# A change to a kernel

A Trainium2 kernel in raw Bass. Each change is traced through the code before it is run; then its result is given, and at the end why.

## The inputs

From the reference program:

~~~python
D_MODEL = 1024
BATCH = 1
SEQ = 2048
DEPTH = 1
CTX_LEN = 256
GRID_W = 64
EXPAND = 2
MIX_WIDTH = EXPAND * D_MODEL
HGRN_WIDTH = MIX_WIDTH // 2
FOURIER_WIDTH = MIX_WIDTH - HGRN_WIDTH
HGRN_HEAD_DIM = 128
HGRN_HEADS = HGRN_WIDTH // HGRN_HEAD_DIM
FOURIER_GROUPS = 4
FOURIER_GROUP_DIM = FOURIER_WIDTH // FOURIER_GROUPS
IN_WIDTH = 5 * HGRN_WIDTH + 2 * FOURIER_WIDTH
CHUNK = 32
POS_BASE = 10000.0
EPS = 1e-6
F_MIN = 1e-6
kernel_name = "hybrid_hgrn2_fnet_prefix"
F32 = jnp.float32
_drawn_inputs = setup_inputs
def setup_inputs(seed: int = 0) -> dict:
    key = jax.random.key(seed)
    ks = jax.random.split(key, 14)
    d = D_MODEL
    nrm = lambda k, s: jax.random.normal(k, s, dtype=F32)
    return {
        "x": nrm(ks[0], (BATCH, SEQ, d)),
        "c": nrm(ks[1], (BATCH, d)),
        "ctx": nrm(ks[2], (BATCH, CTX_LEN, d)),
        "c_ctx": nrm(ks[3], (d,)),
        "norm_w": 1.0 + 0.02 * nrm(ks[4], (DEPTH, d)),
        "w_ada": 0.5 * d ** -0.5 * nrm(ks[5], (DEPTH, d, 3 * d)),
        "b_ada": 0.01 * nrm(ks[6], (DEPTH, 3 * d)),
        "w_in": d ** -0.5 * nrm(ks[7], (DEPTH, d, IN_WIDTH)),
        "lower_bounds": 1.0 + 0.1 * nrm(ks[8], (2, DEPTH, HGRN_WIDTH)),
        "hgrn_norm_w": 1.0 + 0.02 * nrm(ks[9], (DEPTH, HGRN_WIDTH)),
        "w_fourier": FOURIER_GROUP_DIM ** -0.5 * nrm(ks[10], (DEPTH, FOURIER_GROUPS, FOURIER_GROUP_DIM, FOURIER_GROUP_DIM)),
        "b_fourier": 0.01 * nrm(ks[11], (DEPTH, FOURIER_WIDTH)),
        "w_out": MIX_WIDTH ** -0.5 * nrm(ks[12], (DEPTH, MIX_WIDTH, d)),
        "final_norm_w": 1.0 + 0.02 * nrm(ks[13], (d,)),
    }
def setup_inputs(seed=0):
    import zlib
    import numpy as np
    out = dict(_drawn_inputs(seed))
    spreads = {}
    factors = {'ctx': 51.148,
     'c_ctx': 64.0,
     'norm_w': 8.0,
     'b_ada': 8.0,
     'hgrn_norm_w': 27.864,
     'b_fourier': 51.017,
     'final_norm_w': 7.815}
    for name, (base, spread) in spreads.items():
        noise = np.random.default_rng([zlib.crc32(name.encode()), seed]).standard_normal(out[name].shape)
        drawn = base * np.exp(spread * noise) if base else spread * noise
        out[name] = __import__('jax').numpy.asarray(drawn.astype(out[name].dtype))
    for name, factor in factors.items():
        out[name] = (out[name] * factor).astype(out[name].dtype)
    return out
~~~

## The kernel

This version passes the check below. Parts that the changes do not touch are left out, as marked.

~~~python
from contextlib import ExitStack
from dataclasses import dataclass
import concourse.bass as bass
import numpy as np
from concourse import mybir
from concourse.alu_op_type import AluOpType as ALU
F32 = mybir.dt.float32
F32R = mybir.dt.float32r
U8 = mybir.dt.uint8
ACT = mybir.ActivationFunctionType
AX = mybir.AxisListType
P = 128
D = 1024
SEQ = 2048
CTX = 256
GRID_W = 64
KT = D // P
HEADS = 8
# ... lines 19 to 25 left out
NG = SEQ // GRP
# ... lines 27 to 31 left out
def mm3(nc, out, st_hi, st_lo, mv_hi, mv_lo, start, stop):
    nc.tensor.matmul(out, st_hi, mv_hi, start=start, stop=False)
    nc.tensor.matmul(out, st_hi, mv_lo, start=False, stop=False)
    return nc.tensor.matmul(out, st_lo, mv_hi, start=False, stop=stop)
def mm3_by_columns(nc, out, st_hi, st_lo, mv_hi, mv_lo, stop):
    n = out.shape[-1]
    for st, mv in ((st_hi, mv_hi), (st_hi, mv_lo), (st_lo, mv_hi)):
        for cols in (slice(0, n // 2), slice(n // 2, n)):
            last = nc.tensor.matmul(out[:, cols], st, mv[:, cols], start=False, stop=stop and st is st_lo and cols.stop == n)
    return last
# ... lines 42 to 46 left out
class Room:
# ... lines 48 to 53 left out
    def clear(self, pool, but=()):
# ... lines 55 to 60 left out
    def at(self, name, shape, offset, dt=F32):
        return self.nc.alloc_sbuf_tensor_at(f"{self.stage}_{name}", shape, dt, offset=offset)
    def slab(self, name, size):
        self.sb(name, [P, size], U8)
# ... lines 65 to 80 left out
W = 256
H_GROUP = KT * GRP * 4
N_BLOCKS = HG // W
KB = 1024
WORK = 78 * KB
HALF_LINE = 64
@dataclass
class Handover:
# ... lines 89 to 99 left out
    stored: list
# ... lines 101 to 107 left out
    all_stored: int
def front(nc, block, r, work, spare, bank, x_rows, ctx_rows, w_ada, w_in, conds, b_ada, b_ada_cols, norm_w_cols, bounds_cols, row_codes, col_code, masks_in,
          ident, masks, one_minus_lb, h_base, h_hi, h_lo, states, value_rows, tokens, waves_even, waves_odd, waves_mid, middle, middle_col, pair_stored, mid_here, pieces, gate_row):
    H = D // 2
    CT = CTX // P
    NB = N_BLOCKS
    HC = KT * CTX * 4
    VALUE_BLOCK = (0, 1, 5, 14)
    BLOCK_V3, BLOCK_F, BLOCK_Q = 6, 12, 13
    HOME = (0, 1, 0, 0, 0, 0, 1, 1, 1, 1, 1, 1, 0, 1, 0)
# ... lines 118 to 124 left out
    FIRST_FILL = WAVE_FILL + (EVENS + ODDS) * FG
    UNITS = 3 * NG
    LAST_FILL = FIRST_FILL + UNITS
    WAVE_STORE = 3 * KT
    FIRST_STORE = WAVE_STORE + (EVENS + ODDS) * FG
    LAST_STORE = FIRST_STORE + UNITS
    WAVE_BANKS = (0, 1, 2, 3, 5, 6, 7)
    def wave_bank(n_fill):
        return bank[WAVE_BANKS[(n_fill - WAVE_FILL) % len(WAVE_BANKS)]]
    def fill_of(n, f):
        return LAST_FILL + f if n == NB - 1 and f < KT else FILLS.index((n, f))
    def store_of(n, f):
        return LAST_STORE + f if n == NB - 1 else KT * n + f
# ... lines 138 to 144 stand in the diff
    lo = [r.at("lo0", [P, KT, W], work + 16384, F32R), r.at("lo1", [P, KT, W], work + 36864, F32R)]
    out = [r.at(f"out{i}", [P, 2, W], work + 24576 + 2048 * i) for i in range(2)]
    rows_sc = r.at("rows_sc", [P, GRP], work + 24576)
    stage0 = [r.at(f"stage{b}", [P, D], work + 28672 + 4096 * b) for b in range(4)]
    TMP = 3
    tmp = [r.at(f"tmp{i}", [P, GRP], work + 45056 + 2048 * i) for i in range(TMP)]
    col = r.at("col", [P, H], work + 51200)
    junk = r.at("junk", [P, D], work + 53248)
    v_ctx = r.at("v_ctx", [P, CT, HG], work + 45056)
    key = r.at("key", [P, 2, CTX], work + 53248)
    gate = r.at("gate", [P, 2, CTX], work + 55296)
    key_t = r.at("key_t", [P, 2, CT, P], work + 57344)
    state = r.at("state", [P, 2, P], work + 59392)
    little = work + 76 * KB
    w_raw = [r.at(f"w_raw{i}", [P, FG, 2 * P], at) for i, at in enumerate((spare, spare + 4 * KB, work + 60 * KB, work + 64 * KB))]
    w_fold, w_low = ([r.at(f"{n}{k}", [P, FG, P], work + (30 + 4 * k) * KB, dt) for k in range(KT)] for n, dt in (("w_fold", F32), ("w_low", F32R)))
    w_high = [r.at(f"w_high{k}", [P, FG, P], work + (28 + 4 * k) * KB, F32R) for k in range(KT)]
    w_odd = [r.at(f"w_odd{k}", [P, FG, P], work + 2 * k * KB) for k in range(KT)]
    w_mid = r.at("w_mid", [P, KT, 2 * FG], spare + 11712, F32R)
    even_at, odd_at = ([work + at * KB + HALF_LINE for at in places] for places in ((68, 72, 16, 20), (68, 72, 60, 64)))
    token_hi = [[r.at(f"token_hi{o}{i}", [P, GRP], at, F32R) for i, at in enumerate(places)] for o, places in enumerate((even_at, odd_at))]
    token_raw, token_lo = ([[r.at(f"{n}{o}{i}", [P, GRP], at + 2 * KB, dt) for i, at in enumerate(places)]
                            for o, places in enumerate((even_at, odd_at))] for n, dt in (("token_raw", F32), ("token_lo", F32R)))
# ... lines 168 to 177 left out
    w_mod = [r.at(f"w_mod{k}", [P, 2 * D], h_base + at * H_GROUP + k % 2 * 8 * KB) for k, at in enumerate((1, 1, NG + 1, NG + 1, 2, 2, NG + 2, NG + 2))]
    stage1 = [r.at(f"stage1{b}", [P, D], h_base + 3 * H_GROUP + 4096 * b) for b in range(4)]
    stage2 = [r.at(f"stage2{b}", [P, D], h_base + (NG + 3) * H_GROUP + 4096 * b) for b in range(4)]
    stage_c = [r.at(f"stage_c{b}", [P, D], hc_base + HC + 4096 * b) for b in range(CT)]
    row0 = [r.at(f"row0{b}", [P, H], h_base + 2048 * b) for b in range(4)]
    row2 = [r.at(f"row2{b}", [P, H], hc_base + 2048 * b) for b in range(4)]
# ... lines 184 to 189 left out
    lb_in, lb_exp, lb_inv, lb = (r.at(n, [P, 2, HEADS], little + 480 + 64 * i) for i, n in enumerate(("lb_in", "lb_exp", "lb_inv", "lb")))
# ... lines 191 to 203 left out
    stored = [r.sem(f"stored{i}") for i in range(2)]
# ... lines 205 to 234 left out
    def slot(s):
# ... lines 236 to 273 left out
    def _(sp):
# ... lines 275 to 287 left out
        def load_forget(h, p):
            wait_count(sp, lo_done, p)
            for d, c in enumerate((COL_ZF, COL_ZB)):
# ... lines 291 to 307 left out
        def load_tokens(s):
# ... lines 309 to 314 left out
            sp.dma_start(slot(s)[1][:, 0:n], tokens[odd][k * P:(k + 1) * P, at:at + n]).then_inc(token_here[s % 4], DMA)
# ... lines 316 to 374 left out
    def _(v):
# ... lines 376 to 384 left out
        def split_rows(g):
            for k in range(KT):
                e = g * KT + k
                v.wait_ge(modulated, e + 1)
                nc.vector.tensor_copy(h_hi[g][:, k, :], tmp[e % TMP][:]).then_inc(split_hi, 1)
                v.wait_ge(split_hi, e + 1)
                nc.vector.tensor_tensor(h_lo[g][:, k, :], tmp[e % TMP][:], h_hi[g][:, k, :].bitcast(F32),
# ... lines 392 to 401 left out
        def split_block(p, landed, size=W):
            b = HOME[p]
            v.wait_ge(w_here, landed * DMA)
            nc.vector.tensor_copy(hi[b][:, :, 0:size], raw[:, :, 0:size]).then_inc(hi_done, 1)
            v.wait_ge(hi_done, p + 1)
            nc.vector.tensor_tensor(lo[b][:, :, 0:size], raw[:, :, 0:size], hi[b][:, :, 0:size].bitcast(F32),
                                    ALU.subtract).then_inc(lo_done, 1)
        def weigh(h):
# ... lines 410 to 412 left out
            for d in range(2):
                last = nc.vector.tensor_scalar(key[:, d, :], key[:, d, :], one_minus_lb[:, d, h:h + 1], None, ALU.mult)
# ... lines 415 to 430 left out
        def pair_tokens(i):
# ... lines 432 to 434 left out
            nc.vector.tensor_tensor(here[b][:], h_hi[g][:, k, :].bitcast(F32), h_lo[g][:, k, :].bitcast(F32), ALU.add)
            if g:
                nc.vector.tensor_tensor(there[:, GRP:GRP + 1], h_hi[3][:, k, 0:1].bitcast(F32), h_lo[3][:, k, 0:1].bitcast(F32), ALU.add)
            nc.vector.tensor_tensor(there[:, 0:GRP], h_hi[3 - g][:, k, :].bitcast(F32), h_lo[3 - g][:, k, :].bitcast(F32),
# ... lines 439 to 467 left out
        def tokens_low(s):
            odd, j, k = step_of(s)
            high, whole, low = slot(s)
            n = loaded_columns(s)
            v.wait_ge(token_high_done, s + 1)
            if not odd and n < EVEN_N:
                nc.vector.tensor_copy(high[:, n:EVEN_N], h_hi[2][:, k, 0:EVEN_N - n])
                nc.vector.tensor_copy(low[:, n:EVEN_N], h_lo[2][:, k, 0:EVEN_N - n])
# ... lines 476 to 488 left out
        nc.vector.tensor_scalar(one_minus_lb[:], lb_inv[:], -1.0, 1.0, ALU.mult, ALU.add).then_inc(lb_done, 1)
# ... lines 490 to 589 left out
    def _(act):
# ... lines 591 to 617 left out
        def evacuate_rows(n, f):
# ... lines 619 to 621 left out
            wait_count(act, stored[o], n_store // 2 * DMA)
# ... lines 623 to 628 left out
            act.dma_start(token_rows[:, 2 * f:2 * f + 2, n * W:(n + 1) * W], out[o][:]).then_inc(stored[o], DMA)
# ... lines 630 to 641 left out
        def tokens_high(s):
            n = loaded_columns(s)
            act.wait_ge(token_here[s % 4], (s // 4 + 1) * DMA)
            nc.scalar.activation(slot(s)[0][:, 0:n], slot(s)[1][:, 0:n], ACT.Copy).then_inc(token_high_done, 1)
# ... lines 646 to 655 left out
        def evacuate_wave(turn, group):
# ... lines 657 to 663 left out
            act.wait_ge(stored[o], n_store // 2 * DMA)
            nc.scalar.activation(flat, wave_bank(n_fill)[:, 0:size], ACT.Copy).then_inc(evacuated, 1)
            act.wait_ge(evacuated, n_fill + 1)
            act.dma_start(rows_out[group * P:(group + 1) * P, j * size:(j + 1) * size], flat).then_inc(stored[o], DMA)
        def evacuate_first(name, unit):
            n_fill, n_store = FIRST_FILL + unit, FIRST_STORE + unit
            o, group = n_store % 2, unit % NG
            act.wait_ge(product, n_fill + 1)
            act.wait_ge(stored[o], n_store // 2 * DMA)
# ... lines 673 to 675 left out
            act.dma_start(pieces[name][0:P, group * GRP:(group + 1) * GRP], flat).then_inc(stored[o], DMA)
# ... lines 677 to 699 left out
        act.dma_start(masks[:], masks_in).then_inc(masks_in_sem, DMA)
# ... lines 701 to 779 left out
        for group in range(FG):
            evacuate_wave(EVENS + ODDS - 1, group)
        for unit in range(NG):
            evacuate_first("key_f", unit)
        for unit in range(NG, 2 * NG):
            evacuate_first("key_b", unit)
            if unit == NG:
                mid_rows_high()
        for unit in range(2 * NG, 3 * NG):
            evacuate_first("query", unit)
# ... lines 790 to 792 left out
    def _(pe):
# ... lines 794 to 813 left out
        def rows_fill(n, f, p):
# ... lines 815 to 819 left out
            for u in range(2):
                t = 2 * f + u
                at = slice(t % TPG * P, (t % TPG + 1) * P) if f < KT else slice(u * P, (u + 1) * P)
                a_hi, a_lo = (h_hi[t // TPG], h_lo[t // TPG]) if f < KT else (hc_hi, hc_lo)
                for k in range(KT):
                    last = mm3(nc, bank[n_fill % 4][:, u * W:(u + 1) * W], a_hi[:, k, at], a_lo[:, k, at],
                               hi[b][:, k, :], lo[b][:, k, :], k == 0, k == KT - 1)
            last.then_inc(product, 1)
        def first_values(g):
# ... lines 829 to 832 left out
            for k in range(KT):
                pe.wait_ge(split_done, g * KT + k + 1)
                for f in (2 * g, 2 * g + 1):
                    for u in range(2):
                        at = slice((f % 2 * 2 + u) * P, (f % 2 * 2 + u + 1) * P)
                        last = mm3(nc, bank[f % 2 * 2 + u][:, 0:W], h_hi[g][:, k, at], h_lo[g][:, k, at],
                                   hi[b][:, k, :], lo[b][:, k, :], k == 0, k == KT - 1)
# ... lines 840 to 843 left out
        def context_forget(h):
# ... lines 845 to 848 left out
            for d in range(2):
                for k in range(KT):
                    last = mm3(nc, ps_z[:, d, :], hi[b][:, k, d * P:(d + 1) * P], lo[b][:, k, d * P:(d + 1) * P],
# ... lines 852 to 877 left out
        def first_unit(p, at, unit):
            b, n_fill, group = HOME[p], FIRST_FILL + unit, unit % NG
            if unit % NG == 0:
                pe.wait_ge(lo_done, p + 1)
            pe.wait_ge(evacuated, n_fill - 3)
            for k in range(KT):
                operands = (bank[n_fill % 4][:], hi[b][:, k, at:at + P], lo[b][:, k, at:at + P], h_hi[group][:, k, :], h_lo[group][:, k, :])
                if k and unit >= 2 * NG:
                    last = mm3_by_columns(nc, *operands, k == KT - 1)
                else:
                    last = mm3(nc, *operands, k == 0, k == KT - 1)
            last.then_inc(product, 1)
        def wave_step(s):
            odd, j, k = step_of(s)
            size = ODD_N if odd else EVEN_N
            high, whole, low = slot(s)
# ... lines 894 to 897 left out
            for group in range(FG):
                n_fill = WAVE_FILL + FG * turn + group
                if k == 0:
                    pe.wait_ge(evacuated, n_fill - (3 if turn == 0 else len(WAVE_BANKS) - 1))
                    if turn == 1 and group == 0:
                        pe.wait_ge(key_t_copied, HEADS)
                        pe.wait_ge(s_copied, HEADS)
                done = mm3(nc, wave_bank(n_fill)[:, 0:size], w_high[k][:, group, :], w_low[k][:, group, :], high[:, 0:size], low[:, 0:size],
                           k == 0, k == KT - 1)
                if k == KT - 1:
                    done.then_inc(product, 1)
            if not odd:
# ... lines 910 to 913 left out
                done = nc.tensor.matmul(ps_mid[0:FG, :], w_mid[:, k, 0:FG], low[:, 0:size], start=False, stop=k == KT - 1)
            if not odd or k < KT - 1:
                done.then_inc(step_done, 1)
# ... lines 917 to 981 left out
        for unit in range(NG):
            first_unit(BLOCK_F, 0, unit)
        residual_gate(0)
        for unit in range(NG, NG + 2):
            first_unit(BLOCK_F, P, unit)
        residual_gate(1)
        for unit in range(NG + 2, 2 * NG):
            first_unit(BLOCK_F, P, unit)
        for unit in range(2 * NG, 2 * NG + 3):
            first_unit(BLOCK_Q, 0, unit)
# ... lines 992 to 997 left out
    return Handover(z_done=z_done, sig_done=sig_done, key_t_copied=key_t_copied, s_done=s_done, s_copied=s_copied, s_out=s_out,
                    gate_row_done=gate_row_done, gate_added=gate_added, gate_out=gate_out, product=product, evacuated=evacuated,
                    stored=stored, masks_in=masks_in_sem, mid_here=mid_here, wave_fills=FIRST_FILL, first_fills=LAST_FILL, all_fills=LAST_FILL + KT,
                    keys_stored=(FIRST_STORE + 2 * NG) // 2 * DMA, queries_stored=(FIRST_STORE + UNITS) // 2 * DMA,
                    all_stored=(LAST_STORE + KT) // 2 * DMA)
BASE = 8
MID = BASE // 2
LEVELS = (BASE, 16, 32, 64)
MASKED = 3
def score_masks():
    s, t = np.arange(P)[:, None], np.arange(P)[None, :]
    masks = np.zeros((P, 2, MASKED, P), np.uint8)
    for d in range(2):
        a, b = (s, t) if d == 0 else (P - 1 - s, P - 1 - t)
        masks[:, d, 0] = (a // BASE == b // BASE) & (a <= b)
        masks[:, d, 1] = (b // BASE % 2 == 1) & (a // BASE == b // BASE - 1)
        masks[:, d, MASKED - 1] = a // 16 < b // 16
    return masks
# ... lines 1016 to 1032 left out
def heads(nc, block, r, front_room, work, spare, bank, handed, w_in, one_minus_lb, ident, masks, h_hi, h_lo, states, value_rows, scratch, o_rows):
    PROD, OPS, GATED, CHAIN, TOT = 8, 6, 7, 5, 5
    KEYS_T, INC, OUT = 6, 7, 8
    BANK_OF = (1, 2, 2, 2)
    PARTS = [slice(at, at + 32) for at in range(0, P, 32)]
    PIECE_SLOT = (0, 1, 0, 1, 0)
    PIECES_OF = [[(name, h + 1) for name in OF_NEXT] + [(name, h) for name in OF_THIS] for h in range(HEADS - 2)]
    PIECES_OF += [[(name, HEADS - 1) for name in OF_NEXT] + [("gate_f", HEADS - 2)],
                  [("gate_a", HEADS - 2)] + [(name, HEADS - 1) for name in OF_THIS]]
# ... lines 1042 to 1051 stand in the diff
    def tiles(n, offset):
        return r.at(n, [P, TPG, P], offset)
# ... lines 1054 to 1060 stand in the diff
    two_planes = lambda n, offset: r.at(n, [P, 2, GRP], offset)
    query_planes = [two_planes(f"query_planes{d}", PLANES_AT[d] + d * row) for d in range(2)]
    key_planes = [two_planes(f"key_planes{d}", PLANES_AT[d] + (1 - d) * row) for d in range(2)]
    query_far = [query_planes[d][:, d, :] for d in range(2)]
    key_far = [key_planes[d][:, 1 - d, :] for d in range(2)]
    query_turned = [query_planes[d][:, 1 - d, :] for d in range(2)]
    key_turned = [key_planes[d][:, d, :] for d in range(2)]
    value = [[tiles(f"value{d}{b}", at + d * row) for b, at in enumerate((VALUES, GATE_W + 4 * row))] for d in range(2)]
    gate = [piece(f"gate{d}", VALUES + (2 + d) * row) for d in range(2)]
    inverse = [piece(f"inverse{d}", VALUES + (4 + d) * row) for d in range(2)]
    first_half = [piece(f"first_half{d}", QUERY_W + (1 + d) * row) for d in range(2)]
# ... lines 1072 to 1078 stand in the diff
    by_tile = [b[:].rearrange("p (t n) -> p t n", n=P) for b in bank]
    ps = [[by_tile[6 + d], by_tile[d], by_tile[2 + d]] for d in range(2)]
    w_here = r.sem("w_here")
    hi_done, lo_done = r.sem("hi_done"), r.sem("lo_done")
    proj_done, proj_copied = r.sem("proj_done"), r.sem("proj_copied")
    proj_stored = [r.sem(f"proj_stored{b}") for b in range(2)]
# ... lines 1085 to 1131 left out
        at = 2 * GRP // BASE - 2 * GRP // b
        return total[d][:, at:at + GRP // b]
    def halves_at(h, g, slot):
        return sum(map(len, SLOTS_OF[h][:g])) + SLOTS_OF[h][g].index(slot) if slot in SLOTS_OF[h][g] else None
# ... lines 1136 to 1139 left out
    def outputs(pe, h, g):
        n, b = NG * h + g, g % 2
        for d in range(2):
            wait_count(pe, copied[d], MASKED * n + MASKED)
            wait_count(pe, chained[d], CHAIN * n + TPG)
            for t in range(TPG):
# ... lines 1146 to 1148 left out
                done = nc.tensor.matmul(ps[d][2][:, t, :], tile(query_far[d], t), state[d][:, before, :], start=g < NG // 2, stop=True)
            done.then_inc(product[d], 1)
    def rows_out(act, h, g):
        n = NG * h + g
        for d in range(2):
            wait_count(act, product[d], PROD * n + OUT)
            wait_count(act, o_stored[d], n * DMA)
            if n == 0:
                for sem in handed.stored:
                    act.wait_ge(sem, handed.all_stored)
# ... lines 1159 to 1176 left out
    def _(pool):
        def turn(h, first=0):
            for j, (name, head) in list(enumerate(PIECES_OF[h]))[first:]:
                wait_count(pool, lo_done, FIRST_PIECE[h] + j)
                pool.dma_start(raw[:], w_view[:, :, bass.ds(PIECES[name][0] + head * P, P)]).then_inc(w_here, DMA)
        pool.wait_ge(handed.product, handed.wave_fills)
        name, head = PIECES_OF[0][0]
        pool.dma_start(raw[:], w_view[:, :, bass.ds(PIECES[name][0] + head * P, P)]).then_inc(w_here, DMA)
        pool.wait_ge(handed.product, handed.first_fills)
        for d in range(2):
            pool.memset(first_half[d][:], 0.0).then_inc(near_cleared, 1)
        pool.wait_ge(handed.product, handed.all_fills)
        pool.wait_ge(handed.gate_out, N_BLOCKS * DMA)
        for d in range(2):
            pool.memset(near[d][:], 0.0).then_inc(score_cleared, 1)
        turn(0, first=1)
        for h in range(1, HEADS - 1):
            turn(h)
            if h == 2:
                for d in range(2):
                    pool.wait_ge(product[d], PROD * NG * h)
                    pool.wait_ge(o_stored[d], NG * h * DMA)
# ... lines 1199 to 1201 left out
    def _(sp):
# ... lines 1203 to 1222 left out
        def first_loads():
            for o_stage in range(2):
                sp.wait_ge(handed.stored[o_stage], handed.keys_stored)
            sp.wait_ge(handed.z_done, HEADS)
            sp.wait_ge(handed.s_done, HEADS)
            load(0, 0, ("key", "value"))
            for o_stage in range(2):
                sp.wait_ge(handed.stored[o_stage], handed.queries_stored)
            sp.wait_ge(handed.s_out, HEADS * 2 * DMA)
            load(0, 0, ("query",))
            sp.wait_ge(handed.product, handed.first_fills)
            start_state(0)
            sp.wait_ge(handed.gate_row_done, N_BLOCKS)
            sp.wait_ge(handed.product, handed.all_fills)
            for o_stage in range(2):
                sp.wait_ge(handed.stored[o_stage], handed.all_stored)
            sp.wait_ge(handed.gate_out, N_BLOCKS * DMA)
# ... lines 1240 to 1248 left out
                    for b in range(2):
                        wait_count(sp, proj_stored[b], (FIRST_UNIT[h] // 2 + 6) * DMA)
                    load(h + 1, 0, after=NG * h + g)
        first_loads()
        for h in range(HEADS - 1):
            turn(h, False)
# ... lines 1255 to 1261 stand in the diff
                return
            unit, half = n // 2, n % 2
            j, group = unit // NG, unit % NG
            b = PIECE_SLOT[j]
            if group == 0 and half == 0:
                wait_count(pe, lo_done, FIRST_PIECE[h] + j + 1)
            if half == 0:
                if unit < 2:
                    wait_count(pe, proj_copied, FIRST_UNIT[h])
# ... lines 1271 to 1282 stand in the diff
            for d in range(2):
                wait_count(pe, operand[d], OPS * n + 2 + i)
                if i == 0:
                    wait_count(pe, chained[d], CHAIN * n)
                else:
                    wait_count(pe, o_copied[d], n)
                for t in range(TPG):
                    for part in PARTS:
                        done = nc.tensor.matmul(meeting(ps[d][BANK_OF[i]][part, t, part], d, LEVELS[i]), tile(key_far[d], t)[:, part],
                                                meeting(tile(query_far[d], t)[:, part], d, LEVELS[i]), start=True, stop=True)
                done.then_inc(product[d], 1)
        def step(h, g, last):
            n, b = NG * h + g, g % 2
            project_half(h, g, 0)
            for d in range(2):
                wait_count(pe, loaded[d][b], (2 * h + g // 2 + 1) * LOADS * DMA)
                wait_count(pe, operand[d], OPS * n + 1)
                for t in range(TPG):
                    for part in PARTS:
                        for half, keys in enumerate((first_half[d], key[d])):
                            done = nc.tensor.matmul(half_block(ps[d][0][part, t, part], d, half), tile(keys, t)[:, part],
                                                    half_block(tile(query[d], t)[:, part], d, half), start=True, stop=True)
                done.then_inc(product[d], 1)
            if n == 0:
                pe.wait_ge(handed.evacuated, handed.all_fills)
            level_in_parts(n, 0)
            for slot in range(1, 3):
                project_half(h, g, slot)
            level_in_parts(n, 1)
            for slot in range(3, 5):
                project_half(h, g, slot)
            for d in range(2):
                wait_count(pe, operand[d], OPS * n + 4)
            for t in range(TPG):
                for pair in range(2):
                    for d in range(2):
                        s, q = (2 * pair, 2 * pair + 1) if d == 0 else (2 * pair + 1, 2 * pair)
                        done = nc.tensor.matmul(ps[d][2][PARTS[s], t, PARTS[q]], tile(key_far[d], t)[:, PARTS[s]], tile(query_far[d], t)[:, PARTS[q]],
                                                start=True, stop=True)
                        if t == TPG - 1 and pair == 1:
                            done.then_inc(product[d], 1)
            for d in range(2):
                wait_count(pe, operand[d], OPS * n + 5)
            for t in range(TPG):
                for side in range(2):
                    for d in range(2):
                        done = nc.tensor.matmul(ps[d][2][PARTS[2 * d + side], t, (1 - d) * 64:(2 - d) * 64], joint_key(d)[:, 2 * t + d, side, :],
                                                joint_query(d)[:, 2 * t + 1 - d, :, :], start=True, stop=True)
                        if t == TPG - 1 and side == 1:
                            done.then_inc(product[d], 1)
            for slot in range(5, 8):
                project_half(h, g, slot)
            for d in range(2):
                wait_count(pe, operand[d], OPS * n + OPS)
                wait_count(pe, copied[d], MASKED * n + 1)
                wait_count(pe, returned[d], 2 * (n + 1))
                for t in range(TPG):
                    done = nc.tensor.transpose(ps[d][0][:, t, :], tile(key_far[d], t), ident[:])
                done.then_inc(product[d], 1)
            project_half(h, g, 8)
            for d in range(2):
                wait_count(pe, key_t_copied[d], n + 1)
                wait_count(pe, copied[d], MASKED * n + 2)
                for t in range(TPG):
                    done = nc.tensor.matmul(ps[d][1][:, t, :], key_t[d][:, t, :], value[d][b][:, t, :], start=True, stop=True)
                done.then_inc(product[d], 1)
# ... lines 1349 to 1351 left out
        pe.wait_ge(handed.sig_done, HEADS)
        pe.wait_ge(handed.gate_added, N_BLOCKS)
        pe.wait_ge(handed.key_t_copied, HEADS)
        pe.wait_ge(handed.s_copied, HEADS)
# ... lines 1356 to 1361 left out
    def _(act):
        def split_high(h, j):
# ... lines 1364 to 1366 left out
            nc.scalar.activation(hi[PIECE_SLOT[j]][:], raw[:], ACT.Copy).then_inc(hi_done, 1)
# ... lines 1368 to 1371 left out
        def evacuate(h, g, slot):
            n = halves_at(h, g, slot)
            if n is None or n % 2 == 0:
                return
            unit = n // 2
            j, group = unit // NG, unit % NG
            name, head = PIECES_OF[h][j]
            wait_count(act, proj_done, FIRST_UNIT[h] + unit + 1)
            wait_count(act, proj_stored[unit % 2], (FIRST_UNIT[h] // 2 + unit // 2) * DMA)
            nc.scalar.activation(projected[unit % 2][:], ps_proj[unit % 2][:], PIECES[name][1],
                                 scale=PIECES[name][2]).then_inc(proj_copied, 1)
            wait_count(act, proj_copied, FIRST_UNIT[h] + unit + 1)
            act.dma_start(scratch[name][bass.ds(head * P, P), group * GRP:(group + 1) * GRP],
                          projected[unit % 2][:]).then_inc(proj_stored[unit % 2], DMA)
            if group == 0 and j + 1 < len(PIECES_OF[h]):
                split_high(h, j + 1)
        def step(h, g, last):
            n = NG * h + g
            for slot in range(5):
                evacuate(h, g, slot)
# ... lines 1392 to 1397 left out
            for slot in range(5, 9):
                evacuate(h, g, slot)
# ... lines 1400 to 1414 left out
    def _(v):
        def split_low(h, j):
            wait_count(v, hi_done, FIRST_PIECE[h] + j + 1)
            b = PIECE_SLOT[j]
            nc.vector.tensor_tensor(lo[b][:], raw[:], hi[b][:].bitcast(F32), ALU.subtract).then_inc(lo_done, 1)
        def split_due(h, g, level):
            for j in range(len(PIECES_OF[h]) - 1):
                step, slot = [(i, slot) for i, slots in enumerate(SLOTS_OF[h]) for slot in slots][2 * NG * j + 2]
                if (step, 1 if slot < 3 else 2 if slot < 5 else 5 if slot > 6 else 4) == (g, level):
# ... lines 1424 to 1430 left out
        def join_scores(h, g):
            n = NG * h + g
            for d in range(2):
                whole = score[group_of(d, g)]
                v.wait_ge(copied[d], MASKED * n + 1)
                v.wait_ge(copied[1 - d], MASKED * (NG * h + NG - 1 - g) + MASKED)
                nc.vector.tensor_tensor(whole[:], whole[:], near[d][:], ALU.add).then_inc(joined[d], 1)
        def copy_scores(d, g, c, bank):
            into = near[d] if c == 0 and g >= NG // 2 else score[group_of(d, g)]
            dst, mask, src = into[:], masks[:, d, c:c + 1, :], ps[d][bank][:]
# ... lines 1441 to 1443 left out
        def prepare(h, g, part):
            n, b = NG * h + g, g % 2
            for d in range(2):
                if part == 0:
                    wait_count(v, key_here[d], (n + 1) * DMA)
                    nc.vector.tensor_scalar(key[d][:], key[d][:], one_minus_lb[:, d, bass.ds(h, 1)], None,
# ... lines 1450 to 1467 left out
        def first_operands(h, g):
            n, b = NG * h + g, g % 2
            for d in range(2):
# ... lines 1471 to 1475 left out
                near = in_blocks(first_half[d][:], d)
                nc.vector.tensor_tensor(near[:, :, 0:MID - 1], ks[:, :, 0:MID - 1], f[:, :, 1:MID], ALU.mult)
                nc.vector.tensor_copy(near[:, :, MID - 1], ks[:, :, MID - 1])
                nc.vector.tensor_tensor(ks[:, :, 0:MID - 1], ks[:, :, 0:MID - 1], f[:, :, 1:MID], ALU.mult)
                nc.vector.tensor_tensor(ks[:, :, MID:BASE], ks[:, :, MID:BASE], inv[:, :, MID:BASE], ALU.mult).then_inc(operand[d], 1)
        def far_operands(h, g):
            n = NG * h + g
            for d in range(2):
# ... lines 1484 to 1490 left out
                wait_count(v, copied[d], MASKED * n)
                nc.vector.tensor_tensor(total_of(d, BASE), f[:, :, 0], f[:, :, BASE - 1], ALU.mult).then_inc(totalled[d], 1)
        def next_level(n, d, i):
# ... lines 1494 to 1516 left out
            wait_count(v, copied[d], MASKED * n + min(i, MASKED - 1))
            nc.vector.tensor_tensor(total_of(d, 2 * size), tot[:, :, 0, 0], tot[:, :, 1, 0], ALU.mult).then_inc(totalled[d], 1)
        def step(h, g, last):
            n, b = NG * h + g, g % 2
            ends = last and g == NG - 1
            if g < NG // 2:
                if n == 0:
                    v.wait_ge(handed.mid_here, 5 * DMA)
                clear_scores(h, g)
            if n == 0:
                v.wait_ge(score_cleared, 2)
                v.wait_ge(handed.masks_in, DMA)
# ... lines 1529 to 1547 left out
            for d in range(2):
                if g >= NG // 2:
                    v.wait_ge(joined[d], NG // 2 * h + g - NG // 2 + 1)
                else:
                    wait_count(v, copied[d], MASKED * n + 1)
# ... lines 1553 to 1565 left out
            for d in range(2):
                copy_scores(d, g, MASKED - 1, 2)
# ... lines 1568 to 1585 left out
        nc.vector.tensor_copy(hi[0][:], raw[:]).then_inc(hi_done, 1)
        split_low(0, 0)
        v.wait_ge(handed.s_done, HEADS)
# ... lines 1589 to 1592 left out
        v.wait_ge(handed.gate_row_done, N_BLOCKS)
# ... lines 1594 to 1627 left out
def tail(nc, block, r, heads_room, base, bank, left, ident, tables_in, chan_in, sign_cols_in, sign_row_in, w_fourier, b_cols_in, waves_even, waves_odd, middle, middle_col, gate_f, gate_a, y_f,
         x_rows, row_codes, col_code, w_out, o_rows, gate_row, hgrn_cols_in, final_norm_w, out_rows):
    CC = FC // P
    H = D // 2
    F_FIRST = 6
    FOLD, SMALL_W, TAB = 0, 64 * KB + HALF_LINE, 80 * KB + 2 * HALF_LINE
    PARTS, ROWS, LITTLE = 144 * KB + 2 * HALF_LINE, 176 * KB + 3 * HALF_LINE, 204 * KB + 3 * HALF_LINE
    TAB_PLACE = (0, 2, 1, 3)
    def at(name, shape, offset, dt=F32):
        return r.at(name, shape, base + offset, dt)
# ... lines 1638 to 1680 left out
    res_gate, fnw, work, tmp = (at(n, [P, D], ROWS + (8 + 4 * i) * KB) for i, n in enumerate(("res_gate", "fnw", "work", "tmp")))
    row, col = (at(n, [P, H], ROWS + (24 + 2 * i) * KB) for i, n in enumerate(("row", "col")))
# ... lines 1683 to 1693 left out
        return (r.sem(n) for n in names)
# ... lines 1695 to 1699 left out
    g_here, stored = ([r.sem(f"{n}{c}") for c in range(CC)] for n in ("g_here", "stored"))
# ... lines 1701 to 1763 left out
        r.clear(pool, but=LATE)
        heads_room.clear(pool, but=LATE)
    @block.sync
    def _(sp):
# ... lines 1768 to 1771 left out
        def load_u(n):
            group = slice(n * P, (n + 1) * P)
            sp.dma_start(u[0][n % 2][:], waves_even[group, 0:HALF + 1]).then_inc(u_here[n % 2], DMA)
            sp.dma_start(u[1][n % 2][:, 0:HALF], waves_odd[group, :]).then_inc(u_here[n % 2], DMA)
# ... lines 1776 to 1780 left out
        def store_y(n, c):
            at = n * FC + c * P
            sp.wait_ge(y_gated, 2 * n + c + 1)
            sp.dma_start(y_f[at:at + P, :], g[c][:]).then_inc(stored[c], DMA)
# ... lines 1785 to 1796 left out
        def load_x(t):
# ... lines 1798 to 1800 left out
            sp.dma_start(row[:], row_codes[tok, :]).then_inc(x_here[b], DMA)
# ... lines 1802 to 1822 left out
        for n in range(FG):
# ... lines 1824 to 1829 left out
            else:
                sp.wait_ge(p_done, 8 * FG)
                for c in range(CC):
                    sp.wait_ge(stored[c], (FG - 1) * DMA)
                load_f(0)
                load_f(1)
            for c in range(CC):
                store_y(n, c)
                if n < FG - 1:
                    sp.wait_ge(stored[c], (n + 1) * DMA)
# ... lines 1840 to 1846 left out
        for c in range(CC):
            sp.wait_ge(stored[c], FG * DMA)
# ... lines 1849 to 1873 left out
    def _(v):
# ... lines 1875 to 1961 left out
        def reduce_squares(t):
            v.wait_ge(squared, t + 1)
            wait_count(v, inverted, t)
            nc.vector.tensor_reduce(stat[:, 0, :], by_head(work[:]), AX.X, ALU.add).then_inc(reduced, 1)
# ... lines 1966 to 2098 left out
    def _(act):
# ... lines 2100 to 2145 left out
        def square(t):
            act.wait_ge(summed, t + 1)
            wait_count(act, reduced, t)
            nc.scalar.activation(work[:], o[0][t % 2][:], ACT.Square).then_inc(squared, 1)
# ... lines 2150 to 2222 left out
        act.wait_ge(stored[0], FG * DMA)
# ... lines 2224 to 2250 left out
    def _(pe):
        def channel_weights(n):
# ... lines 2253 to 2257 left out
            for i in range(2):
                for half in (slice(0, P), slice(P, FC)):
                    for k in range(CC):
                        done = nc.tensor.matmul(ps_w[i][:, 0, half], chan[:, i, k, :], w[:, k, half],
                                                start=k == 0, stop=k == CC - 1)
                if i:
                    for half in (slice(0, P), slice(P, FC)):
                        for k in range(CC):
                            done = nc.tensor.matmul(ps_mid_w[:, half], chan_mid[:, n, k, :], w[:, k, half],
                                                    start=k == 0, stop=k == CC - 1)
                done.then_inc(cw_done, 1)
# ... lines 2269 to 2275 left out
        def channels(n):
            if n:
                pe.wait_ge(top_copied, 2 * n)
            for f in range(8):
# ... lines 2280 to 2285 left out
                for t in range(2):
                    tile = f % 2 * 2 + t
                    at = slice(a * QUART + tile * P, a * QUART + (tile + 1) * P)
                    done = mm3(nc, ps_p[f % 4][:, t, :], fold_hi[:, at], fold_lo[:, at],
                               cw_hi[:, a // 2, :], cw_lo[:, a // 2, :], True, a >= 2)
                    if a < 2:
                        at = slice((1 - a) * QUART + tile * P, (1 - a) * QUART + (tile + 1) * P)
                        done = nc.tensor.matmul(ps_p[f % 4][:, t, :], mid_st[:, at], mid_w[:], start=False, stop=True)
                done.then_inc(p_done, 1)
        def waves(n, c):
# ... lines 2296 to 2300 left out
            for a in A_ORDER:
# ... lines 2302 to 2306 left out
                if a % 2:
                    for t in range(QT):
                        done = mm3(nc, ps_y[a][:], p_hi[a][:, t, ch], p_lo[a][:, t, ch], tab_hi[a][:, t, :], tab_lo[a][:, t, :],
                                   t == 0, t == QT - 1)
                else:
                    for i, out in enumerate((slice(0, EIGHTH), slice(EIGHTH, QUART))):
                        for t in range(QT // 2):
                            at = i * QT // 2 + t
                            done = mm3(nc, ps_y[a][:, out], p_hi[a][:, at, ch], p_lo[a][:, at, ch], tab_hi[a][:, t, out], tab_lo[a][:, t, out],
                                       t == 0, t == QT // 2 - 1 and (a, i) != (0, 0))
                        if a == i == 0:
                            nc.tensor.matmul(ps_y[0][:, out], mid_hi[0:1, ch], signs, start=False, stop=False)
                            done = nc.tensor.matmul(ps_y[0][:, out], mid_lo[0:1, ch], signs, start=False, stop=True)
                done.then_inc(y_done, 1)
# ... lines 2321 to 2328 left out
        def f_part(t, first, end):
# ... lines 2330 to 2333 left out
            for k in range(first, end):
                if t == 0:
                    pe.wait_ge(w_lo_done, k + 1)
                for j in range(2):
                    cols = slice(j * H, (j + 1) * H)
                    last = mm3(nc, ps_o[t % 3][j][:], f_hi[s][:, k, :], f_lo[s][:, k, :], w_hi[KT + k][:, cols], w_lo[KT + k][:, cols],
# ... lines 2340 to 2342 left out
        def a_part(t, half):
            pe.wait_ge(a_lo_done, t + 1)
            for i in range(half * KT // 2, (half + 1) * KT // 2):
# ... lines 2346 to 2348 left out
                for j in range(2):
                    cols = slice(j * H, (j + 1) * H)
                    last = mm3(nc, ps_o[t % 3][j][:], a_hi[a_set(t)][:, k, :], a_lo[a_set(t)][:, k, :], w_hi[k][:, cols], w_lo[k][:, cols],
# ... lines 2352 to 2397 left out
def program(nc, x, ctx, w_ada, b_ada, w_in, w_fourier, w_out, final_norm_w, conds, b_ada_cols, norm_w_cols, bounds_cols,
# ... lines 2399 to 2410 left out
    with Room(nc, "all") as r, Room(nc, "head") as heads_room:
        ident = r.sb("ident", [P, P])
        r.sb("lead", [P, HALF_LINE], U8)
        base = r.slab("room", TAIL_ROOM)
        spare = r.slab("spare", SPARE)
        pair_stored = [r.sem(f"pair_stored{i}") for i in range(2)]
        mid_here = r.sem("mid_here")
# ... lines 2418 to 2425 stand in the diff
            with Room(nc, "front") as front_room:
                handed = front(nc, block, front_room, work, spare, bank, x[0], ctx[0], w_ada, w_in, conds, b_ada, b_ada_cols, norm_w_cols,
                               bounds_cols, row_codes, col_code, masks_in, ident, masks, one_minus_lb, base, h_hi, h_lo, states,
                               value_rows, tokens, waves_even, waves_odd, waves_mid, middle, middle_col, pair_stored,
                               mid_here, pieces, gate_row)
                left = heads(nc, block, heads_room, front_room, work, spare, bank, handed, w_in, one_minus_lb, ident, masks, h_hi, h_lo,
                             states, value_rows, pieces, o_rows)
# ... lines 2433 to 2451 left out
def kernel(**inputs):
# ... lines 2453 to 2458 left out
    given |= {
# ... lines 2460 to 2465 left out
        "row_codes": np.repeat(row_code, GRID_W, axis=0), "col_code": col_code, "masks": score_masks(),
# ... lines 2467 to 2476 left out
~~~

## The check

Each version is built for the chip and then run in the instruction-level simulator with its race detector on. The run must end, and the outputs must be finite and agree with the reference within bounds. A version can fail by a data race, a semaphore race, a deadlock, NaN or inf, wrong values, a read of memory that it has not written, or a refusal by the build. The simulator fills memory that was never written with NaN and refuses most reads of bytes that still belong to an earlier tile. The race detector takes semaphore waits and drains, with what follows from them, as order. Queue order serves between TensorE's matmuls and transposes, except in the row-tile case below; on another engine it does not order a compute instruction's write after an earlier compute instruction's read, whatever the distance. It also counts as data races, when nothing orders them, two engines on one PSUM bank and 32-partition quadrant, reads included; two matmuls from different row tiles of one tiling mode into one bank and quadrant; and two Pool instructions in which different Q7 cores both read or both write the same 16 partitions, the cores being counted from each operand's start partition. A wait on an engine's compute instruction covers its earlier compute instructions. Most reads of SBUF or PSUM bytes last written under another tensor's name are refused, padding included.

## Change 1, to the kernel above

~~~diff
--- before.py
+++ after.py
@@ -138,7 +138,7 @@
     T_FILLS = NG * KT
     E_ALL = T_FILLS + KT
     TILES = NT + CT
-    hc_base = work + 60 * KB
+    hc_base = work + 60 * KB - HALF_LINE
     hc_hi, hc_lo = r.at("hc_hi", [P, KT, CTX], hc_base, F32R), r.at("hc_lo", [P, KT, CTX], hc_base + HC, F32R)
     raw = r.at("raw", [P, KT, W], work)
     hi = [r.at("hi0", [P, KT, W], work + 8192, F32R), r.at("hi1", [P, KT, W], work + 28672, F32R)]
@@ -1042,10 +1042,9 @@
     EIGHT = (0, 1, 3, 4, 5, 7, 8, 9)
     SLOTS_OF = [[tuple(range(10))] * NG] * (HEADS - 2) + [[EIGHT] * NG, [EIGHT] * (NG - 1) + [()]]
     FIRST_PIECE = [sum(map(len, PIECES_OF[:h])) for h in range(HEADS + 1)]
-    BY_COLUMNS = {(0, 0): 20, **{(h, 0): 22 for h in range(1, HEADS - 1)}, (HEADS - 2, 1): 10, (HEADS - 2, 2): 15,
-                  (HEADS - 1, 0): 22, (HEADS - 1, 1): 22, (HEADS - 1, 2): 10}
     FIRST_UNIT = [NG * n for n in FIRST_PIECE]
-    HC, VALUES, QUERY_W, RAW, GATE_W, OUT_ROWS, LITTLE = (work + i * KB for i in (60, 44, 28, 0, 8, 24, 76))
+    RAW = work
+    HC, VALUES, QUERY_W, GATE_W, OUT_ROWS, LITTLE = (work + HALF_LINE + i * KB for i in (60, 44, 28, 8, 24, 76))
     row = 2 * KB
     def piece(n, offset):
         return r.at(n, [P, GRP], offset)
@@ -1054,7 +1053,7 @@
     raw = r.at("raw", [P, KT, P], HC)
     hi = [r.at(f"hi{b}", [P, KT, P], at, F32R) for b, at in enumerate((HC + 2 * row, GATE_W))]
     lo = [r.at(f"lo{b}", [P, KT, P], at, F32R) for b, at in enumerate((HC + 4 * row, GATE_W + 2 * row))]
-    projected = [piece(f"projected{b}", at) for b, at in enumerate((QUERY_W, GATE_W + 6 * row))]
+    projected = [piece(f"projected{b}", at) for b, at in enumerate((QUERY_W, GATE_W + 7 * row))]
     query = [piece(f"query{d}", VALUES + (6 + d) * row) for d in range(2)]
     key = [piece(f"key{d}", HC + (6 + d) * row) for d in range(2)]
     PLANES_AT = (RAW, spare + 3 * row)
@@ -1072,7 +1071,7 @@
     key_t = [tiles(f"key_t{d}", QUERY_W + (3 + d) * row) for d in range(2)]
     state = [r.at(f"state{d}", [P, TPG + 1, P], QUERY_W + 5 * row + d * (TPG + 1) * P * 4) for d in range(2)]
     total = [r.at(f"total{d}", [P, 2 * GRP // BASE], QUERY_W + 15 * KB + d * KB // 2) for d in range(2)]
-    near = [tiles(f"near{d}", at) for d, at in enumerate((GATE_W + 7 * row, LITTLE))]
+    near = [tiles(f"near{d}", at) for d, at in enumerate((GATE_W + 6 * row, LITTLE))]
     score = [tiles(f"score{g}", spare + g * row if g < NG - 1 else RAW + 3 * row) for g in range(NG)]
     o = [tiles(f"o{d}", OUT_ROWS + d * row) for d in range(2)]
     ps_proj = bank[4:6]
@@ -1255,7 +1254,6 @@
         turn(HEADS - 1, True)
     @block.tensor
     def _(pe):
-        by_columns = {(h, g): BY_COLUMNS.get((h, g), 0) for h in range(HEADS) for g in range(NG)}
         def project_half(h, g, slot):
             n = halves_at(h, g, slot)
             if n is None:
@@ -1271,12 +1269,8 @@
                 else:
                     wait_count(pe, proj_copied, FIRST_UNIT[h] + unit - 1)
             for k in range(half * KT // 2, (half + 1) * KT // 2):
-                operands = (ps_proj[unit % 2][:], hi[b][:, k, :], lo[b][:, k, :], h_hi[group][:, k, :], h_lo[group][:, k, :])
-                if k and slot and by_columns[h, g] > 0:
-                    by_columns[h, g] -= 1
-                    done = mm3_by_columns(nc, *operands, k == KT - 1)
-                else:
-                    done = mm3(nc, *operands, k == 0, k == KT - 1)
+                done = mm3(nc, ps_proj[unit % 2][:], hi[b][:, k, :], lo[b][:, k, :], h_hi[group][:, k, :], h_lo[group][:, k, :],
+                           k == 0, k == KT - 1)
             if half == 1:
                 done.then_inc(proj_done, 1)
         def level_in_parts(n, i):
@@ -2418,8 +2412,8 @@
         bank = [r.ps(f"bank{i}") for i in range(8)]
         work = base + 128 * KB + 3 * HALF_LINE
         with Room(nc, "hidden") as s:
-            masks = s.at("masks", [P, 2, MASKED, P], work + WORK, U8)
-            one_minus_lb = s.at("one_minus_lb", [P, 2, HEADS], work + WORK + 2 * MASKED * P)
+            masks = s.at("masks", [P, 2, MASKED, P], work + WORK + HALF_LINE, U8)
+            one_minus_lb = s.at("one_minus_lb", [P, 2, HEADS], work + WORK + HALF_LINE + 2 * MASKED * P)
             h_hi = [s.at(f"h_hi{g}", [P, KT, GRP], base + g * H_GROUP, F32R) for g in range(NG)]
             h_lo = [s.at(f"h_lo{g}", [P, KT, GRP], base + (NG + g) * H_GROUP, F32R) for g in range(NG)]
         with nc.Block() as block:
~~~

### Trace

1. The diff, hunk by hunk.
 - Front: `hc_base` drops by 64 bytes, moving `hc_hi`, `hc_lo`, `stage_c` and `row2`.
 - Heads: `BY_COLUMNS` goes. `RAW` stays at `work`. HC, VALUES, QUERY_W, GATE_W, OUT_ROWS and LITTLE rise by 64 bytes.
 - `projected1` moves from GATE_W + 6 rows to + 7 rows, and `near0` from + 7 to + 6.
 - PE: the `by_columns` dictionary goes; `project_half` always uses `mm3`.
 - Program: `masks` and `one_minus_lb` rise by 64 bytes.

2. `hc_base`, offsets from `work`. HC is 8*256*4 = 8192, so `hc_hi` is 61376..69568 and `hc_lo` 69568..77760. `stage_c` (2 x 4096) fills `hc_lo` and `row2` (4 x 2048) fills `hc_hi`. `state` ends at 60416. `w_fold7` and `w_low7` cover 59392..61440, so 64 bytes are newly shared. Can `w_fold7` be written while `hc_hi` is live? It also covers `state`, so it must already follow the last use of `state`, and the state matmuls follow the `context_forget` matmuls on PE. The Trainium skill states that MATMULs start and complete in program order. The new 64 bytes inherit that order.

3. The heads' map, in KB, each plus 64 bytes: `hi1` 8..12, `lo1` 12..16, `value` slot 1 16..20, `near0` 20..22, `projected1` 22..24, `o` 24..28, `projected0` 28..30, `first_half` 30..34, `key_t` 34..38, `state` 38..43, `total` 43..44, `value` slot 0 44..48, `gate` 48..52, `inverse` 52..56, `query` 56..60, `raw` 60..64, `hi0` 64..68, `lo0` 68..72, `key` 72..76, `near1` 76..78. `score3` ends at 8 KB flat, below `hi1`. No two of these overlap newly.

4. `masks` starts at 78 KB + 64, where `near1` ends. It holds 2*3*128 = 768 bytes, and `one_minus_lb` adds 64, so the end is `work` + 78 KB + 896, or `base` + 207 KB + 64. Does that leave the slab `room`? `TAIL_ROOM` is not printed, so the total cannot be formed. Every use goes through the same handles, so names stay consistent.

5. PE change. `mm3_by_columns` did the same three products in two halves with `start=False`. Now `mm3` gives `start` at k = 0 and `stop` at k = 7 on one full bank, and `done.then_inc(proj_done, 1)` still fires once per unit at `half == 1`. No count moves. The front still uses `mm3_by_columns`, whose definition remains.

6. A heads buffer's last 64 bytes can reach into a new front neighbour. First `raw`: 64 bytes of `w_raw3` at 64 KB. The Pool load waits `handed.product` at `wave_fills`, after all wave matmuls, which consume what was folded from `w_raw3`. That closes it. `hi0` and `lo0` follow the landed `raw` and lie on the tokens' own 64-byte shifted places.

7. `key1` is 74 KB + 64..76 KB + 64, touching the first 64 bytes of `little`. Could live gate or condition columns sit there? The front's `token_lo` for place 72 has the same extent, 74 KB + 64..76 KB + 64, and the odd waves fill it up to `ODD_N` columns. The tail's `waves_odd` width suggests 512, though `ODD_N` is not printed. With 512 the first 64 bytes of `little` are already rewritten during the waves, before the key load, which waits for `keys_stored`. Nothing printed is placed there; `lb_in` begins at `little + 480`.

8. `value` slot 0 now reaches 48 KB + 64, over `v_ctx` and `w_high5`. The load waits `s_done` at HEADS and `keys_stored`, so both are dead. `query` reaches 60 KB + 64 after `queries_stored` and `s_out`; the front's `w_raw2` is finished. `state` and `first_half` wait `first_fills`, after the last read of `hi1` and `lo1`. `total` reaches 44 KB + 64, where only dead front buffers lie.

9. The swap. Front `out0` is 24..26 KB, read by store DMAs. The buffer at GATE_W + 7 rows ends at 24 KB + 64, over the first 64 bytes of `out0`. Had `near0` stayed, Pool's memset waits only `all_fills` and `gate_out`, neither of which covers `stored`. At + 6 rows `near0` ends at 22 KB + 64, inside the front's `lo0`, whose PE reads `all_fills` covers. That part closes.

10. Is `projected1` ordered after the last DMA that reads `out0`? With 24 + 20 + 12 = 56 as `LAST_STORE` (three even and two odd turns assumed), stores 56..63 are last and store 62 reads `out0`. In the heads, unit 1 ends at slot 3 of step (0, 0), and ACT writes `projected1` after `proj_done`. PE has by then passed `handed.evacuated`, `loaded` and operands 1 to 3. `evacuated` counts copies into `out0`, not the DMA's read. `rows_out` waits `handed.all_stored` at n == 0, but it needs product 8 and so follows unit 1.

11. Does another chain carry `stored` to that point? SP waits `all_stored` late in `first_loads`, after the key, value and query loads of (0, 0); what it then issues is left out. Vector's score work in step 0 waits `score_cleared`, which carries `gate_out`. The front's lines that wait on and issue `gate_out`, lines 1400 to 1414 at the end of ACT's block and Vector's lines 1589 to 1592 are not printed. An order may come through them. The printed lines show neither that order nor its absence across the whole chain.

12. `o` starts at 24 KB + 64 and is written only after `rows_out` waits both `handed.stored` semaphores. `value` slot 1 ends at 20 KB + 64, exactly where `near0` begins. `hi1` and `lo1` of the heads follow Pool loads issued after `all_fills`. These close.

13. Weighing. The arithmetic of the shift is consistent throughout, and the masks move with `near1`. The swap takes the unordered Pool memset off the 64 bytes of `out0`. The riskiest new access is ACT's first write of `projected1` over those bytes. Its order after store 62 rests on a wait upstream of `proj_done` that is not shown. If that wait is missing, the result is a data race. The forecast leans to a pass, with that race as the main alternative.

Verdict before the run: it passes the check (chance of passing: 60 in 100).

### Result

The version failed with a data race.

~~~text
RaceCondition: Single-core race (core 0)
WRITE(head_projected1_5683) without proper synchronization with prior op READ(front_out0_67) that updates front_stored0 to 512, but this WRITE only waited on front_stored0 >= 496. The prior op is SDMA packets on HWDGE queue of Activation (qActDynamicHW) engines 0,1,2,3,4,5,6,7,8,9,10,11,12,13,14,15 (#87 on engine 0).
Prior Instruction I-2066 : ACT DMACopy wait:S[front_evacuated]>=67 out=[dt.float32@value_rows_set+1573632:[[1024, 128], [131072, 2], [1, 256]]] in=[dt.float32@front_out0_67_set:[[512, 128], [256, 2], [1, 256]]] queue=qActDynamicHW mode=Copy oob_is_err=True cce_op=AluOpType.bypass single_packet=False ant_dge_precooked=True  update:S[front_stored0]+=16
Current Instruction I-16977 : ACT Activation wait:S[head_proj_done]>=2 out=[dt.float32@head_projected1_5683_set:[[512, 128], [1, 512]]] in=[dt.float32@all_bank5_set:[[512, 128], [1, 512]], 0, 1, 0] func=ActivationFunctionType.Silu  update:S[head_proj_copied]++1
~~~

## Trying a fix

Step 10 names this fault: `head_projected1` is the write, `front_out0` the read, and I-2066 the store that lifts `front_stored0` to 512. The write carries only `front_stored0 >= 496`. ACT needs `handed.all_stored` on `handed.stored[0]` before unit 1's first copy.

~~~diff
--- before.py
+++ after.py
@@ -1372,4 +1372,6 @@
             name, head = PIECES_OF[h][j]
             wait_count(act, proj_done, FIRST_UNIT[h] + unit + 1)
+            if (h, unit) == (0, 1):
+                act.wait_ge(handed.stored[0], handed.all_stored)
             wait_count(act, proj_stored[unit % 2], (FIRST_UNIT[h] // 2 + unit // 2) * DMA)
             nc.scalar.activation(projected[unit % 2][:], ps_proj[unit % 2][:], PIECES[name][1],
~~~

The new wait reaches 512, so the last store out of `out0` has finished reading before `projected1` is written, and every later write follows on ACT. ACT issued that store itself before the heads, so no cycle can form, and no count or address moves. `out1` stays clear of both projected buffers. The remaining risk is a later 64-byte overlap with a buffer in the left-out lines, such as under `key1`; that seems small. Chance of passing: 86 in 100.

The patched version passed the check.

The run confirms that the one wait closes the race and that no second fault showed; the patched version was not run on a chip. It cures the fault and keeps the whole shift and swap. It gives up only letting ACT's first copy into `projected1`, and what ACT issues after it, run beside the last store's read of `out0`. The wait could also stand on PE ahead of unit 1's `proj_done`, where it would hold back more work.

## Why change 1 failed

The deciding rule comes from the message and from the Trainium skill's page "DMA: Bandwidth & Descriptors": only the full semaphore count shows that a transfer has finished. Before the change the placement protected these lines: `projected1` lay at 20 to 22 KB and `near0` ended at 24 KB, where `out0` starts. A chip enforces no such order either; whether the late write would really catch the DMA was not run.

The trace in hindsight. Step 10 found the fault. Step 11 then let it go, hoping that "An order may come through them", and step 13 rated an unseen wait as likelier than the visible gap.

The printed lines pointed to the race, though the lines left out kept them from proving it. SP's `all_stored` wait follows the loads of key, value and query for (0, 0), so those loads do not carry it. The explicit `handed.all_stored` wait in `rows_out` suggests that ACT has not waited earlier. `gate_out`, carried by `score_cleared`, is a different semaphore: only lines not printed could tie it to `stored`, and the message shows that none had done so before this write.

Step 9 treated the swap as relief for `near0`. The memset did leave `out0`, but the swap moved the 64-byte overlap to ACT's write and added no order for it; the patched version orders the write.

To carry over. When buffers are shifted by a part line or swap places, recheck each one's new end against the earlier stage's buffers. Where such a buffer is read by a store DMA, find the wait for the full completion count ahead of the first write, since the count waited for before that store was issued is one store short.
